# Expert loop rescheduled: second-block selection planned one pair ahead, next-pair gather moved to the second expert, previous-pair output sums moved to the first

A Trainium2 kernel in raw Bass, reviewed for correctness before it was run.

## The reference

~~~python
import math
import jax, jax.numpy as jnp
from jax import lax
import numpy as np
D_MODEL = 1024
BATCH = 1
SEQ = 256
DEPTH = 1
N_META = 16
N_HEADS = 8
HEAD_DIM = 64
ATTN_WIDTH = N_HEADS * HEAD_DIM
IDX_HEADS = 8
IDX_DIM = 64
TOPK_MAX = 256
Q_BLOCK = 64
CONV_CH = 512
CONV_WIDTH = 31
N_BUCKETS = 32
MAX_DISTANCE = 128
N_EXPERTS = 32
TOP_K_EXPERTS = 4
D_FF = 1024
SWIGLU_LIMIT = 7.0
SWIGLU_ALPHA = 1.702
EPS = 1e-6
IDX_SCALE = (IDX_DIM ** -0.5) * (IDX_HEADS ** -0.5)
COL_Q = ATTN_WIDTH
COL_K = ATTN_WIDTH
COL_V = ATTN_WIDTH
COL_IQ = IDX_HEADS * IDX_DIM
COL_IK = IDX_DIM
COL_IW = IDX_HEADS
COL_GLU = 2 * CONV_CH
COL_GATE = 2 * D_MODEL
SPLIT_POINTS = (COL_Q,
                COL_Q + COL_K,
                COL_Q + COL_K + COL_V,
                COL_Q + COL_K + COL_V + COL_IQ,
                COL_Q + COL_K + COL_V + COL_IQ + COL_IK,
                COL_Q + COL_K + COL_V + COL_IQ + COL_IK + COL_IW,
                COL_Q + COL_K + COL_V + COL_IQ + COL_IK + COL_IW + COL_GLU)
IN_COLS = COL_Q + COL_K + COL_V + COL_IQ + COL_IK + COL_IW + COL_GLU + COL_GATE
kernel_name = "hybrid_dsa_conformer_moe_block"
def rmsnorm(x, g):
    xf = x.astype(jnp.float32)
    y = xf * lax.rsqrt(jnp.mean(xf * xf, axis=-1, keepdims=True) + EPS)
    return (y * g.astype(jnp.float32)).astype(x.dtype)
def t5_bucket(n):
    max_exact = N_BUCKETS // 2
    nf = jnp.maximum(n, 1).astype(jnp.float32)
    large = max_exact + (jnp.log(nf / max_exact) / math.log(MAX_DISTANCE / max_exact)
                         * (N_BUCKETS - max_exact)).astype(jnp.int32)
    large = jnp.minimum(large, N_BUCKETS - 1)
    return jnp.where(n < max_exact, n, large)
def sparse_attention(q, k, v, iq, ik, iw, rel_bias, topk):
    B, T = q.shape[0], q.shape[1]
    nb = -(-T // Q_BLOCK)
    Tp = nb * Q_BLOCK
    def to_blocks(a):
        a = jnp.pad(a, [(0, 0), (0, Tp - T)] + [(0, 0)] * (a.ndim - 2))
        return jnp.moveaxis(a.reshape((B, nb, Q_BLOCK) + a.shape[2:]), 1, 0)
    key_pos = jnp.arange(T, dtype=jnp.int32)
    starts = jnp.arange(nb, dtype=jnp.int32) * Q_BLOCK
    gather = jax.vmap(lambda kb, ib: kb[ib])
    def block(args):
        qb, iqb, iwb, start = args
        qpos = start + jnp.arange(Q_BLOCK, dtype=jnp.int32)
        s = jnp.einsum('bqhd,bsd->bqhs', iqb, ik).astype(jnp.float32)
        score = jnp.einsum('bqh,bqhs->bqs', iwb.astype(jnp.float32), jax.nn.relu(s)) * IDX_SCALE
        causal = key_pos[None, :] <= qpos[:, None]
        score = jnp.where(causal[None], score, -jnp.inf)
        _, sel = lax.top_k(score, topk)
        k_sel = gather(k, sel)
        v_sel = gather(v, sel)
        logits = jnp.einsum('bqhd,bqkhd->bhqk', qb, k_sel).astype(jnp.float32) * (HEAD_DIM ** -0.5)
        dist = qpos[None, :, None] - sel
        bias = rel_bias[t5_bucket(jnp.maximum(dist, 0))]
        logits = logits + jnp.moveaxis(bias, 3, 1).astype(jnp.float32)
        logits = jnp.where((dist >= 0)[:, None], logits, -jnp.inf)
        p = jax.nn.softmax(logits, axis=-1).astype(v.dtype)
        return jnp.einsum('bhqk,bqkhd->bqhd', p, v_sel)
    out = lax.map(block, (to_blocks(q), to_blocks(iq), to_blocks(iw), starts))
    out = jnp.moveaxis(out, 0, 1).reshape(B, Tp, N_HEADS * HEAD_DIM)
    return out[:, :T]
def conformer_conv(u, conv_w, conv_b, ln_g, ln_b, w_conv_out):
    a, g = jnp.split(u, 2, axis=-1)
    y = a * jax.nn.sigmoid(g)
    y = lax.conv_general_dilated(y, conv_w[:, None, :].astype(y.dtype), window_strides=(1,),
                                 padding=[(CONV_WIDTH - 1, 0)],
                                 dimension_numbers=('NWC', 'WIO', 'NWC'),
                                 feature_group_count=CONV_CH) + conv_b
    yf = y.astype(jnp.float32)
    mu = jnp.mean(yf, axis=-1, keepdims=True)
    var = jnp.mean(jnp.square(yf - mu), axis=-1, keepdims=True)
    yf = (yf - mu) * lax.rsqrt(var + EPS) * ln_g.astype(jnp.float32) + ln_b.astype(jnp.float32)
    y = jax.nn.silu(yf).astype(u.dtype)
    return y @ w_conv_out
def moe_ffn(h, w_router, b_router, w_ug, b_ug, w_down, b_down):
    B, T, D = h.shape
    hf = h.reshape(B * T, D)
    logits = (hf @ w_router + b_router).astype(jnp.float32)
    vals, idx = lax.top_k(logits, TOP_K_EXPERTS)
    gates = jax.nn.softmax(vals, axis=-1)
    combine = jnp.sum(jax.nn.one_hot(idx, N_EXPERTS, dtype=jnp.float32) * gates[..., None], axis=1)
    def expert(acc, params):
        wug, bug, wd, bd, c = params
        ug = hf @ wug + bug
        gate = jnp.minimum(ug[:, :D_FF], SWIGLU_LIMIT)
        up = jnp.clip(ug[:, D_FF:], -SWIGLU_LIMIT, SWIGLU_LIMIT)
        act = (up + 1.0) * gate * jax.nn.sigmoid(SWIGLU_ALPHA * gate)
        y = act @ wd + bd
        return acc + c[:, None].astype(y.dtype) * y, None
    acc, _ = lax.scan(expert, jnp.zeros_like(hf), (w_ug, b_ug, w_down, b_down, combine.T))
    return acc.reshape(B, T, D)
def setup_inputs(seed: int = 0) -> dict:
    key = jax.random.key(seed)
    ks = jax.random.split(key, 24)
    f32 = jnp.float32
    nrm = lambda k, shape, s: jax.random.normal(k, shape, f32) * s
    return {
        "x": nrm(ks[0], (BATCH, SEQ, D_MODEL), 1.0),
        "meta_tokens": nrm(ks[1], (N_META, D_MODEL), 1.0),
        "rel_bias": nrm(ks[2], (N_BUCKETS, N_HEADS), 0.5),
        "norm_mix": 1.0 + nrm(ks[3], (DEPTH, D_MODEL), 0.02),
        "w_in": nrm(ks[4], (DEPTH, D_MODEL, IN_COLS), D_MODEL ** -0.5),
        "b_gate": nrm(ks[5], (DEPTH, 2 * D_MODEL), 0.1),
        "w_attn_out": nrm(ks[6], (DEPTH, ATTN_WIDTH, D_MODEL), ATTN_WIDTH ** -0.5),
        "conv_w": nrm(ks[7], (DEPTH, CONV_WIDTH, CONV_CH), CONV_WIDTH ** -0.5),
        "conv_b": nrm(ks[8], (DEPTH, CONV_CH), 0.01),
        "conv_ln_g": 1.0 + nrm(ks[9], (DEPTH, CONV_CH), 0.02),
        "conv_ln_b": nrm(ks[10], (DEPTH, CONV_CH), 0.01),
        "w_conv_out": nrm(ks[11], (DEPTH, CONV_CH, D_MODEL), CONV_CH ** -0.5),
        "w_out": nrm(ks[12], (DEPTH, D_MODEL, D_MODEL), D_MODEL ** -0.5),
        "norm_ffn": 1.0 + nrm(ks[13], (DEPTH, D_MODEL), 0.02),
        "w_router": nrm(ks[14], (DEPTH, D_MODEL, N_EXPERTS), D_MODEL ** -0.5),
        "b_router": nrm(ks[15], (DEPTH, N_EXPERTS), 0.01),
        "w_up_gate": nrm(ks[16], (DEPTH, N_EXPERTS, D_MODEL, 2 * D_FF), D_MODEL ** -0.5),
        "b_up_gate": nrm(ks[17], (DEPTH, N_EXPERTS, 2 * D_FF), 0.01),
        "w_down": nrm(ks[18], (DEPTH, N_EXPERTS, D_FF, D_MODEL), D_FF ** -0.5),
        "b_down": nrm(ks[19], (DEPTH, N_EXPERTS, D_MODEL), 0.01),
        "norm_final": 1.0 + nrm(ks[20], (D_MODEL,), 0.02),
    }
def reference(x, meta_tokens, rel_bias, norm_mix, w_in, b_gate, w_attn_out, conv_w, conv_b,
              conv_ln_g, conv_ln_b, w_conv_out, w_out, norm_ffn, w_router, b_router,
              w_up_gate, b_up_gate, w_down, b_down, norm_final):
    B, S, D = x.shape
    topk = min(TOPK_MAX, S // 4)
    meta = jnp.broadcast_to(meta_tokens[None].astype(x.dtype), (B, N_META, D))
    h = jnp.concatenate([meta, x], axis=1)
    T = h.shape[1]
    for l in range(DEPTH):
        hn = rmsnorm(h, norm_mix[l])
        proj = hn @ w_in[l]
        q, k, v, iq, ik, iw, glu_in, gate_in = jnp.split(proj, SPLIT_POINTS, axis=-1)
        q = q.reshape(B, T, N_HEADS, HEAD_DIM)
        k = k.reshape(B, T, N_HEADS, HEAD_DIM)
        v = v.reshape(B, T, N_HEADS, HEAD_DIM)
        iq = iq.reshape(B, T, IDX_HEADS, IDX_DIM)
        y_a = sparse_attention(q, k, v, iq, ik, iw, rel_bias, topk) @ w_attn_out[l]
        y_b = conformer_conv(glu_in, conv_w[l], conv_b[l], conv_ln_g[l], conv_ln_b[l], w_conv_out[l])
        g_a, g_b = jnp.split(jax.nn.sigmoid(gate_in + b_gate[l]), 2, axis=-1)
        h = h + (g_a * y_a + g_b * y_b) @ w_out[l]
        h = h + moe_ffn(rmsnorm(h, norm_ffn[l]), w_router[l], b_router[l], w_up_gate[l],
                        b_up_gate[l], w_down[l], b_down[l])
    return rmsnorm(h, norm_final)[:, N_META:]
_drawn_inputs = setup_inputs
def setup_inputs(seed=0):
    import zlib
    import numpy as np
    out = dict(_drawn_inputs(seed))
    spreads = {}
    factors = {'conv_b': 4.287,
     'conv_ln_g': 3.755,
     'conv_ln_b': 8.0,
     'b_router': 3.087,
     'b_up_gate': 8.0,
     'b_down': 8.0,
     'norm_final': 2.952}
    for name, (base, spread) in spreads.items():
        noise = np.random.default_rng([zlib.crc32(name.encode()), seed]).standard_normal(out[name].shape)
        drawn = base * np.exp(spread * noise) if base else spread * noise
        out[name] = __import__('jax').numpy.asarray(drawn.astype(out[name].dtype))
    for name, factor in factors.items():
        out[name] = (out[name] * factor).astype(out[name].dtype)
    return out
~~~

## The kernel before

This version passed the check below.

Parts that the change does not touch are left out, as marked.

~~~python
from contextlib import ExitStack
import numpy as np
import concourse.bass as bass
from concourse import mybir
F32 = mybir.dt.float32
I32 = mybir.dt.int32
U32 = mybir.dt.uint32
ALU = mybir.AluOpType
ACT = mybir.ActivationFunctionType
AX_X = mybir.AxisListType.X
P = 128
META = 16
D = 1024
KD = D // P
SEQ = 256
QT = SEQ // P
T = META + SEQ
HEADS = 8
DH = 64
HP = HEADS // 2
TOPK = 64
IDX_SCALE = (64 ** -0.5) * (8 ** -0.5)
CH = 512
CT = CH // P
TAPS = 31
NB = 32
E = 32
FF = 1024
CAP = 64
PASS_CAP = 2 * CAP
PASSES = SEQ // PASS_CAP
PAIRS = E // 2
EPS = 1e-6
FAR = -1.0e30
TAKEN = -3.0e38
NTOE = 2 * T - 1
C_Q, C_K, C_V, C_IQ, C_IK, C_IW, C_GLU, C_GATE = 0, 512, 1024, 1536, 2048, 2112, 2120, 3144
UNIT_COLS = 256
SLOT = 2048
KEY0 = [0, META, META + P]
KEYN = [META, P, P]
SEEN = [META + P, T]
FRONT = [("in", C_GLU + CH), ("in", C_GLU), ("in", C_GLU + CH + UNIT_COLS), ("in", C_GLU + UNIT_COLS),
# ... lines 44 to 48 left out
NF = len(FRONT)
UP_UNITS, DOWN_UNITS = KD, FF // P
PAIR_UNITS = 2 * UP_UNITS + DOWN_UNITS
BODY_UNITS = 2 * PAIR_UNITS
RING = 12
assert BODY_UNITS % RING == 0
TURNS = BODY_UNITS // RING
V_MIX, V_FFN, V_CB, V_LG, V_LB, V_BG = 0, 8, 16, 20, 24, 28
V_ROWS = 44
# ... lines 58 to 61 left out
def layer(nc, x, meta, rel_bias, norm_mix, w_in, b_gate, w_attn_out, conv_w, conv_b, ln_g, ln_b,
          w_conv_out, w_out, norm_ffn, w_router, b_router, w_ug, b_ug, w_down, b_down, norm_final,
          bucket_rows, order_rows, out):
    with ExitStack() as ctx:
        def sb(name, shape, dt=F32):
            return ctx.enter_context(nc.sbuf_tensor(name, shape, dt))
        def sem(name):
            return ctx.enter_context(nc.semaphore(name))
# ... lines 70 to 166 left out
        dram_toe = nc.dram_tensor("toeplitz_rows", (P, HEADS, NTOE), F32, kind="Internal").ap()
        ps = [ctx.enter_context(nc.psum_tensor(f"bank{i}", [P, 512], F32)) for i in range(8)]
# ... lines 169 to 282 left out
        NT = len(tiles)
        U_AO, U_CO, U_WO = 21, 23, 25
# ... lines 285 to 289 left out
        CONSTS = 13 + PASSES + 1
# ... lines 291 to 385 left out
        def _(act):
# ... lines 387 to 396 left out
            for i in (2, 0, 1):
                act.wait_ge(x_loaded[i] if i < QT else meta_loaded, 16)
                rows = x_nat[:, i, :] if i < QT else meta_nat[0:META, :]
                n = P if i < QT else META
# ... lines 401 to 418 left out
            def read_tile(n):
# ... lines 420 to 428 left out
                elif kind == "ik" and i == 0:
                    act.wait_ge(pool_done, CONSTS)
                    nc.scalar.copy(ik_half[0:64, 0, :], bank[0:64, 0:T]).then_inc(idx_ready, 1)
                    ins = nc.scalar.copy(iw_t[64:72, :], bank[64:72, META:T])
                elif kind == "ik":
# ... lines 434 to 436 left out
                elif kind == "k":
                    nc.scalar.copy(k_half[0:64, 2 * i, :], bank[0:64, 0:T]).then_inc(idx_ready, 1)
                    ins = nc.scalar.copy(k_half[64:128, 2 * i + 1, :], bank[64:128, 0:T])
                elif kind == "v":
# ... lines 441 to 542 left out
            n_bodies = act.value_load(bodies[0:1, 0:1], min_val=PAIRS // 2,
                                      max_val=PASSES * PAIRS // 2)
            for signal in (sig_ready[1], actt_ready[1], givet_ready[1], y_act, y_more_act):
                act.sem_inc(signal, 1)
            def expert(g, b, e, blocks):
                n = 4 * g + (2 * b + e)
                for q in range(blocks):
                    act.wait_ge(gate_read[q], n + (1 + q))
                    act.wait_ge(act_ready[0], n + (1 + q))
                    act.wait_ge(act_ready[1], n + 1)
# ... lines 553 to 558 left out
                    if (q, e) == (0, 1):
                        act.wait_ge(givet_ps_ready[0], 2 * g + (b + 1))
                        nc.scalar.copy(give_t, up_ps[:, 0:SEQ]).then_inc(givet_ready[0], 1)
                if blocks == 2:
                    act.wait_ge(givet_ps_ready[1], n + 2)
                    nc.scalar.copy(give_more_t[:, e], t1_ps[:, :].rearrange("p (c t) -> p c t", c=2)
                                   ).then_inc(givet_ready[1], 1)
                else:
                    for signal in (sig_ready[1], actt_ready[1], givet_ready[1]):
                        act.wait_ge(signal, n + 1)
                        act.sem_inc(signal, 1)
            with act.Fori(0, n_bodies) as g:
                for b in range(2):
# ... lines 572 to 593 left out
        def _(dve):
# ... lines 595 to 600 left out
            dve.wait_ge(root_ready, 2)
            for signal in (meta_loaded, *x_loaded):
                dve.wait_ge(signal, 16)
            link(nc.vector.reciprocal(stat[:, 6:8], stat[:, 3:5]))
            link(nc.vector.reciprocal(stat[0:META, 8:9], stat[0:META, 5:6]))
            for i in range(3):
                n = P if i < QT else META
                rows = x_nat[:, i, :] if i < QT else meta_nat[0:META, :]
                nc.vector.tensor_scalar(x_scaled[0:n, i, :], rows, stat[0:n, 6 + i:7 + i], None,
                                        ALU.mult).then_inc(scaled_ready, 1)
# ... lines 611 to 629 left out
            for m in range(QT * HEADS):
# ... lines 631 to 635 left out
                nc.vector.scalar_tensor_tensor(
                    out=score[:, i, 0:w], in0=relu[:, m % 2, 0:w], scalar=iw[:, i, h:h + 1],
                    in1=(score if h else seen_bias)[:, i, 0:w], op0=ALU.mult,
                    op1=ALU.add).then_inc(relu_used, 1)
            dve.wait_ge(relu_used, QT * HEADS)
# ... lines 641 to 650 left out
            def convolve():
                for j in range(TAPS):
                    for c in range(CT):
                        src = glu[:, c, META + j:META + j + SEQ]
                        if j == 0:
                            ins = nc.vector.tensor_scalar(conv[:, c, :], src, cw[:, c, 0:1],
                                                          vec[:, V_CB + c:V_CB + c + 1], ALU.mult, ALU.add)
                        else:
                            ins = nc.vector.scalar_tensor_tensor(
                                out=conv[:, c, :], in0=src, scalar=cw[:, c, j:j + 1],
# ... lines 661 to 701 left out
            softmax_scale(1)
            for half in range(2):
                for k in range(KD):
                    n = NT + half * KD + k
                    dve.wait_ge(tile_ready, n + 1)
                    if half == 0:
                        dve.wait_ge(tile_act, NT - 4)
                        nc.vector.tensor_tensor(merged[:, k, :], ps[n % 4][:, 0:SEQ], gates[:, k, :],
                                                ALU.mult).then_inc(tile_dve, 1)
                    else:
                        nc.vector.tensor_tensor(gates[:, KD + k, :], ps[n % 4][:, 0:SEQ],
                                                gates[:, KD + k, :], ALU.mult).then_inc(tile_dve, 1)
# ... lines 714 to 721 left out
            for i in range(QT):
                if i == 0:
                    dve.wait_ge(h2_ps_ready, 1)
                else:
                    dve.wait_ge(unit_used, NF)
                for c in range(2):
# ... lines 728 to 769 left out
            def experts_at(n):
                return [dve.value_load(order_of[0:1, bass.ds(n + e, 1)], min_val=0, max_val=E * PASSES + 1)
                        for e in range(2)]
            def one_hot(experts, q, dst, weighted, signal):
                for i in range(QT):
                    for e in range(2):
                        nc.vector.tensor_scalar(
                            dst[:, i, e * CAP:(e + 1) * CAP], number[:, q * CAP:(q + 1) * CAP],
                            place[:, i, bass.ds(experts[e], 1)],
                            weight[:, i, bass.ds(experts[e], 1)] if weighted else None,
                            ALU.is_equal, *([ALU.mult] if weighted else [])).then_inc(signal, 1)
            def plan_pick(experts, bank):
                one_hot(experts, 0, pick[0], False, pick_ready)
                for e in range(2):
                    nc.vector.tensor_copy(choose[0:E, bank, e * CAP:(e + 1) * CAP],
                                          ident[0:E, bass.ds(experts[e] % E, 1)].broadcast_to([E, CAP])
                                          ).then_inc(pick_ready, 1)
            def copy_picked(dst, q, value):
                dve.wait_ge(gather_ready[q], value)
                for j, src in enumerate((t0_ps, t1_ps)):
                    g_ffn = vec[:, V_FFN + 4 * j:V_FFN + 4 * j + 4].unsqueeze(2).broadcast_to([P, 4, P])
                    nc.vector.tensor_tensor(dst[:, 4 * j:4 * j + 4, :],
                                            src[:, :].rearrange("p (k n) -> p k n", k=4), g_ffn,
                                            ALU.mult).then_inc(picked_ready[q], 1)
            plan_pick([0, 1], 0)
            dve.wait_ge(weight_ps_ready, 1)
            link(nc.vector.tensor_copy(rank[:, 3 * E:3 * E + 1], ps[0][0:E, SEQ:SEQ + 1]))
            per_expert = ps[5][:, QT * E:(QT + 1) * E]
            dve.wait_ge(router_loaded, 48)
            link(nc.vector.scalar_tensor_tensor(out=rank[:, 0:E], in0=ps[5][0:E, QT * E:(QT + 1) * E],
                                                scalar=float(E), in1=rank_rows[:, 0:E],
                                                op0=ALU.mult, op1=ALU.add))
            link(nc.vector.scalar_tensor_tensor(out=rank[:, 3 * E + 1:3 * E + 2], in0=rank[:, 3 * E:3 * E + 1],
                                                scalar=float(E), in1=rank_rows[:, 2 * E + 1:2 * E + 2],
                                                op0=ALU.mult, op1=ALU.add))
            link(nc.vector.tensor_scalar(rank[:, E:2 * E], rank[:, 0:E], rank[:, 3 * E + 1:3 * E + 2], None,
                                         ALU.is_gt))
            link(nc.vector.tensor_reduce(rank[:, 3 * E + 2:3 * E + 3], rank[:, E:2 * E], AX_X, ALU.add))
            nc.vector.tensor_scalar(rank[:, 2 * E:3 * E], rank_rows[:, E:2 * E], rank[:, 3 * E + 2:3 * E + 3],
                                    None, ALU.is_equal).then_inc(rank_ready, 1)
            nc.vector.tensor_copy(combine_t[:], ps[0][0:E, 0:SEQ]).then_inc(ct_ready, 1)
            link(nc.vector.tensor_reduce(counts[:, 0:1], per_expert, AX_X, ALU.max))
            link(nc.vector.tensor_scalar(counts[:, 4:5], counts[:, 0:1], float(PASS_CAP),
                                         float(PAIRS // 2), ALU.is_gt, ALU.mult))
            link(nc.vector.tensor_scalar(bodies[:], counts[:, 4:5], float(PAIRS // 2), None, ALU.add))
            copy_picked(picked[:, 0], 0, 1)
            dve.wait_ge(order_ps_ready, 1)
            for q in range(PASSES):
                link(nc.vector.tensor_scalar(two_blocks[0:1, q * E:(q + 1) * E], ps[4][0:1, E:2 * E],
                                             float(q * PASS_CAP + CAP), None, ALU.is_gt), behind=1)
                link(nc.vector.tensor_scalar(order_of[0:1, q * E + 2:(q + 1) * E], ps[4][0:1, 2:E],
                                             float(q * E), None, ALU.add), behind=1)
            link(nc.vector.memset(counts[:, 7:8], 0.0))
            nc.vector.memset(counts[:, 6:7], 0.0).then_inc(plan_ready, 1)
            for q in range(1, PASSES):
                link(nc.vector.tensor_scalar(place[:, :, q * E:(q + 1) * E], place[:, :, 0:E],
                                             -float(q * PASS_CAP), None, ALU.add), behind=1)
            for q in range(PASSES):
                link(nc.vector.tensor_copy(weight[:, :, q * E:(q + 1) * E], combine_w[:]), behind=1)
            link(nc.vector.memset(counts[:, 7:8], 0.0))
            dve.wait_ge(plan_ready, 1)
            for signal, n in ((pick2_ready, 1), (give2_ready, 1), (picked_ready[1], 1), (gate_read[1], 1),
                              (clipped[0], 2), (clipped[1], 2), (act_ready[0], 1), (act_ready[1], 1),
                              (y_dve, 1), (y_more_dve, 1)):
                dve.sem_inc(signal, n)
            n_bodies = dve.value_load(bodies[0:1, 0:1], min_val=PAIRS // 2,
                                      max_val=PASSES * PAIRS // 2)
            dve.wait_ge(give_zeroed, 4)
            def count_on(signal, before, n):
                dve.wait_ge(signal, before)
                dve.sem_inc(signal, n)
            def expert(g, b, e, blocks, which):
                if blocks == 2:
                    for i in range(QT):
                        for c in range(2):
                            at = c * P + c * CAP
                            expert_at = bass.ds(which, 1)
                            nc.vector.tensor_scalar(
                                give_more[e][:, i, at:at + CAP], number[:, CAP:2 * CAP],
                                place[:, i, expert_at], weight[:, i, expert_at],
                                ALU.is_equal, ALU.mult).then_inc(give2_ready, 1)
                n = 4 * g + (2 * b + e)
                for q in range(blocks):
                    dve.wait_ge(unit_used, g * BODY_UNITS + (NF + b * PAIR_UNITS + (e + 1) * UP_UNITS))
                    gate, lin = ((gate_ps, up_ps), (t0_ps, t1_ps))[q]
                    nc.vector.tensor_scalar(glu_steps[:, 0, :], gate[:, :], 7.0, None,
                                            ALU.min).then_inc(gate_read[q], 1)
                    dve.wait_ge(act_ready[0], n + (1 + q))
                    dve.wait_ge(act_ready[1], n + 1)
# ... lines 859 to 861 left out
                    nc.vector.scalar_tensor_tensor(
                        out=glu_steps[:, 2, :], in0=glu_steps[:, 2, :], scalar=1.0, in1=glu_steps[:, 0, :],
                        op0=ALU.add, op1=ALU.mult).then_inc(clipped[q], 1)
                    dve.wait_ge(clipped[q], 2 * n + 4)
                    dve.wait_ge(sig_ready[q], n + (1 + q))
                    nc.vector.tensor_tensor(glu_steps[:, 3, :], glu_steps[:, 2, :], glu_steps[:, 1, :],
                                            ALU.mult).then_inc(act_ready[q], 1)
                if blocks == 1:
                    count_on(give2_ready, 4 * n + 1, 4)
                    count_on(gate_read[1], n + 1, 1)
                    count_on(clipped[1], 2 * n + 2, 2)
                    count_on(act_ready[1], n + 1, 1)
            with dve.Fori(0, n_bodies) as g:
                for b in range(2):
                    two = [dve.value_load(two_blocks[0:1, bass.ds(4 * g + (2 * b + e), 1)], min_val=0, max_val=1)
                           for e in range(2)]
                    now, then = experts_at(4 * g + 2 * b), experts_at(4 * g + (2 * b + 2))
                    with dve.If(two[0] + two[1] > 0):
                        one_hot(now, 1, pick[1], False, pick2_ready)
                        copy_picked(picked2, 1, 2 * g + (b + 2))
                    with dve.Else():
                        count_on(pick2_ready, 8 * g + (4 * b + 1), 4)
                        count_on(picked_ready[1], 4 * g + (2 * b + 1), 2)
                    one_hot(now, 0, give, True, pick_ready)
                    plan_pick(then, 1 - b)
                    for e in range(2):
                        with dve.If(two[e] > 0):
                            expert(g, b, e, 2, now[e])
                        with dve.Else():
                            expert(g, b, e, 1, now[e])
                        if e == 0:
                            copy_picked(picked[:, 1 - b], 0, 2 * g + (b + 2))
                    dve.wait_ge(unit_used, g * BODY_UNITS + (NF + (b + 1) * PAIR_UNITS))
                    nc.vector.tensor_copy(y_pair[:, 512:1024], t1_ps[:, :]).then_inc(y_dve, 1)
                    with dve.If(two[1] > 0):
                        nc.vector.tensor_copy(y_more[:, 1, :], up_ps[:, :]).then_inc(y_more_dve, 1)
                    with dve.Else():
                        count_on(y_more_dve, 2 * g + (b + 1), 1)
            dve.wait_ge(combined, 1)
            for i in range(QT):
                for c in range(2):
                    part = h2[:, i, c * 512:(c + 1) * 512]
                    nc.vector.tensor_tensor(part, acc[2 * i + c][:, :], part, ALU.add).then_inc(sum_ready, 1)
            dve.wait_ge(fin_root, 1)
            nc.vector.reciprocal(stat[:, 6:8], stat[:, 8:10]).then_inc(sum_ready, 1)
            dve.wait_ge(sum_ready, 5)
            dve.wait_ge(gfin_loaded, 16)
            for i in range(QT):
                nc.vector.scalar_tensor_tensor(out=x_nat[:, i, :], in0=h2[:, i, :], scalar=stat[:, 6 + i:7 + i],
                                               in1=gfin, op0=ALU.mult, op1=ALU.mult).then_inc(fin_ready, 1)
        @block.tensor
        def _(pe):
# ... lines 914 to 936 left out
            def project(n):
                kind, i, u, c = tiles[n]
                if n >= 4:
                    pe.wait_ge(*read_by(n - 4))
                bank = ps[n % 4]
                if kind == "v":
                    ws = [front_unit(u + j, UNIT_COLS) for j in range(2)]
                    for j, w in enumerate(ws):
                        for k in range(KD):
                            ins = mm(bank[0:KEYN[i], j * UNIT_COLS:(j + 1) * UNIT_COLS],
                                     hn[:, k, KEY0[i]:KEY0[i] + KEYN[i]], w[:, k, :],
                                     start=(k == 0), stop=(k == KD - 1))
                elif kind == "ik":
                    w = front_unit(u, C_GLU - C_IK)
                    rows = slice(0, 72) if i == 0 else slice(64, 128)
                    cols = slice(0, 72) if i == 0 else slice(0, 64)
                    for k in range(KD):
                        ins = mm(bank[rows, 0:T], w[:, k, cols], hn[:, k, :], start=(k == 0), stop=(k == KD - 1))
                else:
                    w = front_unit(u, UNIT_COLS)
                    t0 = 0 if kind in ("g", "a", "k") else META
                    for k in range(KD):
                        ins = mm(bank[:, 0:T - t0], w[:, k, c:c + P], hn[:, k, t0:T],
                                 start=(k == 0), stop=(k == KD - 1))
                ins.then_inc(tile_ready, 1)
                nxt = tiles[n + 1][2] if n + 1 < NT else U_AO
                if nxt != u:
                    pe.wait_ge(tile_ready, n + 1)
# ... lines 965 to 1017 left out
            def attend(i):
                r0 = 0 if i == 0 else 5
                pe.wait_ge(prob_ready, i + 1)
                pe.wait_ge(logit_ready, QT * HEADS)
                r = r0
                for s in range(2 + i):
                    for half in range(2):
                        if r >= 4:
                            pe.wait_ge(attn_copied, r - 3)
                        for j in range(4):
                            ins = nc.tensor.transpose(
                                ps[4 + r % 4][0:KEYN[s], j * P:(j + 1) * P],
                                probs[i][:, 4 * half + j, KEY0[s]:KEY0[s] + KEYN[s]], ident[:])
                        ins.then_inc(attn_ps_ready, 1)
                        r += 1
                pe.wait_ge(attn_copied, r)
                bank = ps[4 + r % 4]
                for h in range(HEADS):
                    for s in range(2 + i):
                        ins = mm(bank[(h % 2) * DH:(h % 2 + 1) * DH, (h // 2) * P:(h // 2 + 1) * P],
                                 v_sb[0:KEYN[s], s, h * DH:(h + 1) * DH], probs_t[0:KEYN[s], s, h, :],
                                 start=(s == 0), stop=(s == 1 + i))
                ins.then_inc(attn_ps_ready, 1)
            attend(0)
            attend(1)
            for half, (u, src) in enumerate(((U_AO, attn), (U_CO, conv))):
                ws = [front_unit(u + j, D, 2) for j in range(2)]
                if half == 0:
                    pe.wait_ge(attn_copied, 12)
                else:
                    pe.wait_ge(conv_out_ready, 1)
                for k in range(KD):
                    n = NT + half * KD + k
                    pe.wait_ge(*read_by(n - 4))
                    for q in range(4):
                        ins = mm(ps[n % 4][:, 0:SEQ], ws[q // 2][:, q % 2, k * P:(k + 1) * P], src[:, q, :],
                                 start=(q == 0), stop=(q == 3))
                    ins.then_inc(tile_ready, 1)
                pe.wait_ge(tile_ready, NT + (half + 1) * KD)
                pe.sem_inc(unit_used, 2)
            pe.wait_ge(attn_copied, 12)
            ws = [front_unit(U_WO + j, D, 2) for j in range(KD // 2)]
            for i in range(QT):
                for k in range(KD):
                    if i == 0:
                        pe.wait_ge(merged_ready, 2 * (k + 1))
                    for c in range(2):
                        ins = mm(ps[4 + 2 * i + c][:, :], merged[:, k, i * P:(i + 1) * P],
                                 ws[k // 2][:, k % 2, c * 512:(c + 1) * 512], start=(k == 0), stop=(k == KD - 1))
                    if i == 1 and k % 2:
                        ins.then_inc(unit_used, 1)
                    elif k == KD - 1:
                        ins.then_inc(h2_ps_ready, 1)
            for i in range(QT):
# ... lines 1072 to 1074 left out
                for k in range(KD):
                    c0 = (k % 2) * SEQ + i * P
                    ins = nc.tensor.transpose(ps[k // 2][:, c0:c0 + P], h_scaled[:, i, k * P:(k + 1) * P],
                                              ident[:])
                    if i == 1 and k % 2:
                        ins.then_inc(hst_ready, 1)
            pe.wait_ge(router_loaded, 48)
# ... lines 1082 to 1087 left out
            for i in range(QT):
                o = ps[4][:, i * E:(i + 1) * E]
                mm(o, ones[0:1, :], br_sb[:], start=True, stop=False)
                if i == 0:
                    pe.wait_ge(rpart_copied, 1)
                    pe.wait_ge(fold_ready, 1)
                ins = mm(o, rpart[:, i * P:(i + 1) * P], fold[:], start=False, stop=True)
            ins.then_inc(rlog_ready, 1)
            pe.wait_ge(choice_ready, 1)
            mm(ps[5][:, 0:E], before[:], chosen[:, 0, :], start=True, stop=True)
            mm(ps[5][:, E:2 * E], ones[:], chosen[:, 0, :], start=True, stop=False)
            mm(ps[5][:, E:2 * E], before[:], chosen[:, 1, :], start=False, stop=True)
            mm(ps[5][:, 2 * E:3 * E], ones[:], chosen[:, 0, :], start=True, stop=False)
            mm(ps[5][:, 2 * E:3 * E], ones[:], chosen[:, 1, :], start=False, stop=True).then_inc(place_ps_ready, 1)
            pe.wait_ge(weight_ready, 1)
            for i in range(QT):
# ... lines 1104 to 1107 left out
            def gather(q):
                for k in range(KD):
                    for i in range(QT):
                        ins = mm((t0_ps, t1_ps)[k // 4][:, (k % 4) * P:(k % 4 + 1) * P],
                                 h_scaled[:, i, k * P:(k + 1) * P], pick[q][:, i, :],
                                 start=(i == 0), stop=(i == QT - 1))
                ins.then_inc(gather_ready[q], 1)
# ... lines 1115 to 1123 left out
            for i in range(QT):
                for c in range(2):
                    mm(acc[2 * i + c][:, :], combine_t[:, i * P:(i + 1) * P], bd_sb[:, c * 512:(c + 1) * 512],
                       start=True, stop=False, skip_group_check=True)
            for signal in (gather_ready[1], actt_ps_ready[1], givet_ps_ready[1]):
                pe.sem_inc(signal, 1)
            pe.wait_ge(plan_ready, 1)
            n_bodies = pe.value_load(bodies[0:1, 0:1], min_val=PAIRS // 2,
                                     max_val=PASSES * PAIRS // 2)
            def unit(g, b, j):
                u = NF + b * PAIR_UNITS + j
                pe.wait_ge(slot_loaded[slot_of(u)], g * (16 * TURNS) + 16 * (loads_before(u) + 1))
                return ring[:, slot_of(u), :]
            def count_on(signal, before):
                pe.wait_ge(signal, before)
                pe.sem_inc(signal, 1)
            def add_outputs(n):
                for i, c in [(i, c) for i in range(QT) for c in range(2)][slice(0, 3) if n == 3 else slice(3, 4)]:
                    ins = mm(acc[2 * i + c][:, :], give_t[:, i * P:(i + 1) * P],
                             y_pair[:, c * 512:(c + 1) * 512], start=False, stop=False, skip_group_check=True)
                return ins
            def expert(g, b, e, blocks):
                n = 4 * g + (2 * b + e)
                pe.wait_ge(clipped[0], 2 * n + 2)
                if e == 1 and blocks == 2:
                    pe.wait_ge(actt_ready[1], n + 1)
                    pe.wait_ge(givet_ready[1], n + 1)
                    pe.wait_ge(picked_ready[0], 4 * g + (2 * b + 4))
                outs = [(q, c, ((gate_ps, up_ps), (t0_ps, t1_ps))[q][c // 2], c % 2)
                        for q in range(blocks) for c in range(4)]
                for q, c, bank, half in outs[::-1]:
                    if e == 1 and (q, c) == (0, 1):
                        pe.wait_ge(actt_ready[0], n)
                    mm(bank[half * CAP:(half + 1) * CAP, :], choose[0:E, b, e * CAP:(e + 1) * CAP],
                       bu_sb[:, c * 512:(c + 1) * 512], start=True, stop=False)
                for k in range(UP_UNITS):
                    w = unit(g, b, e * UP_UNITS + k)
                    for q, c, bank, half in outs:
                        tokens = (picked[:, b], picked2)[q]
                        ins = mm(bank[half * CAP:(half + 1) * CAP, :], tokens[:, k, e * CAP:(e + 1) * CAP],
                                 w[:, c * 512:(c + 1) * 512], start=False, stop=(k == UP_UNITS - 1))
                    ins.then_inc(unit_used, 1)
                if e == 1:
                    add_outputs(3)
                def transpose_act(q):
                    pe.wait_ge(act_ready[q], n + 2)
                    for j in range(4):
                        ins = nc.tensor.transpose((gate_ps, t0_ps)[q][:, j * P:(j + 1) * P],
                                                  glu_steps[:, 3, j * P:(j + 1) * P], ident[:])
                    ins.then_inc(actt_ps_ready[q], 1)
                def transpose_give():
                    add_outputs(1)
                    for i in range(QT):
                        ins = nc.tensor.transpose(up_ps[:, i * P:(i + 1) * P], give[:, i, :], ident[:])
                    ins.then_inc(givet_ps_ready[0], 1)
                if blocks == 2:
                    transpose_act(0)
                    if e == 1:
                        transpose_give()
                    pe.wait_ge(clipped[1], 2 * n + 4)
                if e == 0:
                    pe.wait_ge(pick_ready, 20 * g + (6 + 10 * (b + 1)))
                    gather(0)
                if blocks == 1:
                    transpose_act(0)
                    if e == 1:
                        transpose_give()
                    count_on(actt_ps_ready[1], n + 1)
                    count_on(givet_ps_ready[1], n + 1)
                else:
                    if e == 0:
                        pe.wait_ge(picked_ready[0], 4 * g + (2 * b + 4))
                    transpose_act(1)
                    pe.wait_ge(give2_ready, 4 * n + 5)
                    for c in range(2):
                        for i in range(QT):
                            ins = nc.tensor.transpose(t1_ps[:, c * SEQ + i * P:c * SEQ + (i + 1) * P],
                                                      give_more[e][:, i, c * P:(c + 1) * P], ident[:])
                    ins.then_inc(givet_ps_ready[1], 1)
            def down(g, b, more):
                if more:
                    pe.wait_ge(givet_ready[0], 2 * g + (b + 1))
                for f in range(DOWN_UNITS):
                    if f % 2 == 0:
                        both = [unit(g, b, 2 * UP_UNITS + f + e).rearrange("p (f n) -> p f n", f=2)
                                for e in range(2)]
                    for c, bank in enumerate((t0_ps, t1_ps)):
                        for e in range(2):
                            ins = mm(bank[e * CAP:(e + 1) * CAP, :], act_t[0][:, e, f, :],
                                     both[e][:, f % 2, c * 512:(c + 1) * 512],
                                     start=(f == 0), stop=(f == DOWN_UNITS - 1))
                    for e in more:
                        bank = (gate_ps, up_ps)[e]
                        for c in range(2):
                            ins = mm(bank[c * CAP:(c + 1) * CAP, :], act_t[1][:, e, f, :],
                                     both[e][:, f % 2, c * 512:(c + 1) * 512],
                                     start=(f == 0), stop=(f == DOWN_UNITS - 1))
                    if f % 2:
                        ins.then_inc(unit_used, 2)
                if not more:
                    pe.wait_ge(givet_ready[0], 2 * g + (b + 1))
                for e in more:
                    pe.wait_ge((y_more_act, y_more_dve)[e], 2 * g + (b + 2))
                    for i in range(QT):
                        for c in range(2):
                            ins = mm(acc[2 * i + c][:, :], give_more_t[:, e, c, i * P:(i + 1) * P],
                                     y_more[:, e, :], start=False, stop=False, skip_group_check=True)
            with pe.Fori(0, n_bodies) as g:
                for b in range(2):
                    two = [pe.value_load(two_blocks[0:1, bass.ds(4 * g + (2 * b + e), 1)], min_val=0, max_val=1)
                           for e in range(2)]
                    for signal in (y_act, y_dve, y_more_act, y_more_dve):
                        pe.wait_ge(signal, 2 * g + (b + 1))
                    with pe.If(two[0] + two[1] > 0):
                        pe.wait_ge(pick2_ready, 8 * g + (4 * b + 5))
                        gather(1)
                        pe.wait_ge(picked_ready[1], 4 * g + (2 * b + 3))
                    with pe.Else():
                        count_on(gather_ready[1], 2 * g + (b + 1))
                    pe.wait_ge(picked_ready[0], 4 * g + (2 * b + 2))
                    for e in range(2):
                        with pe.If(two[e] > 0):
                            expert(g, b, e, 2)
                        with pe.Else():
                            expert(g, b, e, 1)
                    pe.wait_ge(actt_ready[0], 4 * g + (2 * b + 2))
                    pe.wait_ge(actt_ready[1], 4 * g + (2 * b + 3))
                    pe.wait_ge(givet_ready[1], 4 * g + (2 * b + 3))
                    pe.wait_ge(picked_ready[0], 4 * g + (2 * b + 4))
                    which = two[0] + 2 * two[1]
                    with pe.If(which < 2):
                        with pe.If(which < 1):
                            down(g, b, [])
                        with pe.Else():
                            down(g, b, [0])
# ... lines 1259 to 1266 left out
            pe.wait_ge(y_dve, 2 * n_bodies + 1)
            add_outputs(3)
            add_outputs(1).then_inc(combined, 1)
def bucket_rows():
    j = np.arange(NTOE)
# ... lines 1272 to 1296 left out
def kernel(**inputs):
# ... lines 1298 to 1303 left out
    whole = ("meta_tokens", "rel_bias", "norm_final")
    nc = bacc.Bacc("TRN2", target_bir_lowering=False, num_devices=1)
    arrays, args = {}, []
    for name in order:
        v = a[name] if name in whole else a[name][0]
        arrays["in_" + name] = v
        args.append(nc.dram_tensor("in_" + name, v.shape, F32, kind="ExternalInput").ap())
    arrays["in_bucket_rows"] = bucket_rows()
    args.append(nc.dram_tensor("in_bucket_rows", (NB + 1, NTOE), F32, kind="ExternalInput").ap())
    arrays["in_order_rows"] = order_rows()
    args.append(nc.dram_tensor("in_order_rows", (E, 2 * E + 2), F32, kind="ExternalInput").ap())
    args.append(nc.dram_tensor("out", (SEQ, D), F32, kind="ExternalOutput").ap())
# ... lines 1316 to 1319 left out
~~~

## The change

The change shortens the wait at the start of each expert pair. The one-hot `pick[1]` for a pair's second block is now built one pair early, beside `plan_pick`, so that `gather(1)` can start at once. While `picked2` is copied out, TensorE already issues the first expert's bias matmuls, and the `picked_ready[1]` wait moves down to where it is needed. The previous pair's `add_outputs` fills the first expert's idle time, and the gather for the next pair fills the second expert's.

~~~diff
--- before.py
+++ after.py
@@ -791,8 +791,9 @@
                     nc.vector.tensor_tensor(dst[:, 4 * j:4 * j + 4, :],
                                             src[:, :].rearrange("p (k n) -> p k n", k=4), g_ffn,
                                             ALU.mult).then_inc(picked_ready[q], 1)
             plan_pick([0, 1], 0)
+            one_hot([0, 1], 1, pick[1], False, pick2_ready)
             dve.wait_ge(weight_ps_ready, 1)
             link(nc.vector.tensor_copy(rank[:, 3 * E:3 * E + 1], ps[0][0:E, SEQ:SEQ + 1]))
             per_expert = ps[5][:, QT * E:(QT + 1) * E]
             dve.wait_ge(router_loaded, 48)
@@ -827,9 +828,9 @@
             for q in range(PASSES):
                 link(nc.vector.tensor_copy(weight[:, :, q * E:(q + 1) * E], combine_w[:]), behind=1)
             link(nc.vector.memset(counts[:, 7:8], 0.0))
             dve.wait_ge(plan_ready, 1)
-            for signal, n in ((pick2_ready, 1), (give2_ready, 1), (picked_ready[1], 1), (gate_read[1], 1),
+            for signal, n in ((give2_ready, 1), (picked_ready[1], 1), (gate_read[1], 1),
                               (clipped[0], 2), (clipped[1], 2), (act_ready[0], 1), (act_ready[1], 1),
                               (y_dve, 1), (y_more_dve, 1)):
                 dve.sem_inc(signal, n)
             n_bodies = dve.value_load(bodies[0:1, 0:1], min_val=PAIRS // 2,
@@ -876,21 +877,20 @@
                     two = [dve.value_load(two_blocks[0:1, bass.ds(4 * g + (2 * b + e), 1)], min_val=0, max_val=1)
                            for e in range(2)]
                     now, then = experts_at(4 * g + 2 * b), experts_at(4 * g + (2 * b + 2))
                     with dve.If(two[0] + two[1] > 0):
-                        one_hot(now, 1, pick[1], False, pick2_ready)
                         copy_picked(picked2, 1, 2 * g + (b + 2))
                     with dve.Else():
-                        count_on(pick2_ready, 8 * g + (4 * b + 1), 4)
                         count_on(picked_ready[1], 4 * g + (2 * b + 1), 2)
                     one_hot(now, 0, give, True, pick_ready)
                     plan_pick(then, 1 - b)
+                    one_hot(then, 1, pick[1], False, pick2_ready)
                     for e in range(2):
                         with dve.If(two[e] > 0):
                             expert(g, b, e, 2, now[e])
                         with dve.Else():
                             expert(g, b, e, 1, now[e])
-                        if e == 0:
+                        if e == 1:
                             copy_picked(picked[:, 1 - b], 0, 2 * g + (b + 2))
                     dve.wait_ge(unit_used, g * BODY_UNITS + (NF + (b + 1) * PAIR_UNITS))
                     nc.vector.tensor_copy(y_pair[:, 512:1024], t1_ps[:, :]).then_inc(y_dve, 1)
                     with dve.If(two[1] > 0):
@@ -1147,52 +1147,58 @@
                 pe.wait_ge(clipped[0], 2 * n + 2)
                 if e == 1 and blocks == 2:
                     pe.wait_ge(actt_ready[1], n + 1)
                     pe.wait_ge(givet_ready[1], n + 1)
-                    pe.wait_ge(picked_ready[0], 4 * g + (2 * b + 4))
                 outs = [(q, c, ((gate_ps, up_ps), (t0_ps, t1_ps))[q][c // 2], c % 2)
                         for q in range(blocks) for c in range(4)]
-                for q, c, bank, half in outs[::-1]:
+                for q, c, bank, half in (outs if e == 0 else outs[::-1]):
                     if e == 1 and (q, c) == (0, 1):
                         pe.wait_ge(actt_ready[0], n)
+                    if e == 0 and (q, c) == (1, 0):
+                        pe.wait_ge(picked_ready[1], 4 * g + (2 * b + 3))
                     mm(bank[half * CAP:(half + 1) * CAP, :], choose[0:E, b, e * CAP:(e + 1) * CAP],
                        bu_sb[:, c * 512:(c + 1) * 512], start=True, stop=False)
+                if e == 0 and blocks == 1:
+                    pe.wait_ge(picked_ready[1], 4 * g + (2 * b + 3))
                 for k in range(UP_UNITS):
                     w = unit(g, b, e * UP_UNITS + k)
                     for q, c, bank, half in outs:
                         tokens = (picked[:, b], picked2)[q]
                         ins = mm(bank[half * CAP:(half + 1) * CAP, :], tokens[:, k, e * CAP:(e + 1) * CAP],
                                  w[:, c * 512:(c + 1) * 512], start=False, stop=(k == UP_UNITS - 1))
                     ins.then_inc(unit_used, 1)
-                if e == 1:
+                if e == 0:
                     add_outputs(3)
                 def transpose_act(q):
                     pe.wait_ge(act_ready[q], n + 2)
                     for j in range(4):
                         ins = nc.tensor.transpose((gate_ps, t0_ps)[q][:, j * P:(j + 1) * P],
                                                   glu_steps[:, 3, j * P:(j + 1) * P], ident[:])
                     ins.then_inc(actt_ps_ready[q], 1)
                 def transpose_give():
-                    add_outputs(1)
                     for i in range(QT):
                         ins = nc.tensor.transpose(up_ps[:, i * P:(i + 1) * P], give[:, i, :], ident[:])
                     ins.then_inc(givet_ps_ready[0], 1)
                 if blocks == 2:
                     transpose_act(0)
-                    if e == 1:
+                    if e == 0:
+                        add_outputs(1)
+                    else:
                         transpose_give()
                     pe.wait_ge(clipped[1], 2 * n + 4)
-                if e == 0:
+                if e == 1:
                     pe.wait_ge(pick_ready, 20 * g + (6 + 10 * (b + 1)))
                     gather(0)
                 if blocks == 1:
                     transpose_act(0)
-                    if e == 1:
+                    if e == 0:
+                        add_outputs(1)
+                    else:
                         transpose_give()
                     count_on(actt_ps_ready[1], n + 1)
                     count_on(givet_ps_ready[1], n + 1)
                 else:
-                    if e == 0:
+                    if e == 1:
                         pe.wait_ge(picked_ready[0], 4 * g + (2 * b + 4))
                     transpose_act(1)
                     pe.wait_ge(give2_ready, 4 * n + 5)
                     for c in range(2):
@@ -1234,11 +1240,10 @@
                            for e in range(2)]
                     for signal in (y_act, y_dve, y_more_act, y_more_dve):
                         pe.wait_ge(signal, 2 * g + (b + 1))
                     with pe.If(two[0] + two[1] > 0):
-                        pe.wait_ge(pick2_ready, 8 * g + (4 * b + 5))
+                        pe.wait_ge(pick2_ready, 8 * g + (4 * b + 4))
                         gather(1)
-                        pe.wait_ge(picked_ready[1], 4 * g + (2 * b + 3))
                     with pe.Else():
                         count_on(gather_ready[1], 2 * g + (b + 1))
                     pe.wait_ge(picked_ready[0], 4 * g + (2 * b + 2))
                     for e in range(2):
~~~

## The check

The check is the build for the chip, then a run in the instruction-level simulator with its race detector on. The run must end, and the outputs must be finite and agree with the reference within bounds. The ways it can end:

A. it passes
B. a data race: two accesses to the same memory (SBUF, PSUM or DRAM) that nothing orders, a PSUM bank conflict among them
C. a semaphore race: a wait that different increments can meet, or an increment or clear that is not ordered with a wait and can change what the wait sees
D. deadlock or hang: instructions wait on each other for ever, whether the build finds the cycle, the simulator stops, or the run times out
E. NaN or inf turns up in an output or on the way
F. wrong values: finite, but they differ from the reference by more than the check allows
G. a read of memory that was never written or still holds another tile's data, or an access out of bounds
H. the build refuses the kernel: no space, an operand or instruction that the hardware rules do not allow, or a check of the builder such as low-precision accumulation
I. the chip stops the program with an error

## The review, before the run

Let t = 2g+b be the trip and n = 2t+e the expert. Each pair falls into a case [two0, two1].

**`pick2_ready`.** The prologue `one_hot` gives 4 and each trip adds 4. The wait `8 * g + (4 * b + 4)` is 4(t+1), so the count is exact. The dropped initial increment matches the dropped +1.

**`pick[1]` reuse.** The rewrite follows `copy_picked(picked2, 1, ...)`, which waits for `gather_ready[1]` ≥ t+2. If both experts are light, nobody reads `pick[1]`, and VectorE's later waits on `clipped` separate its two writes. This assumes in-order completion on that engine. Safe.

**`picked_ready[1]`.** It is 1+2(t+1) = 2t+3 on both VectorE branches. Both paths of e == 0 now wait for that before the k loop. On trip 0 this also puts the earlier `add_outputs(3)` behind VectorE's `give_zeroed` wait.

**`add_outputs` at e == 0.** `y_act` and `y_dve` were awaited at the top of the trip, and `givet_ready[0]` in the previous `down`. `give_t` is overwritten only after this trip's `transpose_give`. Safe.

**`give`.** For e == 1 with two blocks, `transpose_give` now precedes the `pick_ready` wait. The `act_ready[0]` wait in `transpose_act(0)` comes from a later VectorE instruction, so in-order completion covers it.

**`pick[0]`, `choose`, `picked`.** `gather_ready[0]` ≥ t+2 is awaited before the next `plan_pick`. `picked_ready[0]` ≥ 2t+4 is awaited before `down` overwrites t0/t1. Safe.

**Deadlock.** In [0,1] and [1,1], TensorE waits for `picked_ready[0]` after `gather(0)`. VectorE reaches that copy once its e == 1 expert ends. That needs `sig_ready[1]`, which needs only transposes already issued. No cycle.

**`t0_ps` and `t1_ps` under the moved `gather(0)`.**
- [0,0]: the last readers are the previous pair's y copies, already awaited. Safe.
- [0,1] and [1,1]: e == 1 starts with waits on `actt_ready[1]` and `givet_ready[1]` ≥ n+1. `clipped[1]` ≥ 2n+4 then covers VectorE's reads before `gather(0)`. Safe.
- [1,0]: expert 0 ends with `transpose_act(1)` into `t0_ps` and the `give_more` transposes into `t1_ps`. ScalarE copies these out, the last being `nc.scalar.copy(give_more_t[:, e], t1_ps...)`, which raises `givet_ready[1]`.
  - Expert 1 then runs with `blocks == 1`, so it skips the guard `if e == 1 and blocks == 2`.
  - Before `gather(0)` it waits only on `clipped[0]` ≥ 2n+2, `actt_ready[0]` ≥ n, weight slots and `pick_ready`.
  - `clipped[0]` and `pick_ready` come from VectorE before ScalarE's copy. `actt_ready[0]` signals the first block's copy, and ScalarE reads `t1_ps` only after its q loop.
  - `transpose_act(0)`, whose `act_ready[0]` wait would imply ScalarE had moved on, comes after `gather(0)` on this path. The `actt_ready[1]`/`givet_ready[1]` waits before `down` come later still.
  - TensorE's write is therefore unordered with ScalarE's read of the same bank. The Trainium skill's PSUM page says that such accesses must be guarded by bank and quadrant. The old code gathered at e == 0, before these transposes.

Eight units of up-projection lie between, so the copy has probably finished and the values would be right. A happens-before detector still objects.

**Does [1,0] occur?** A two-block expert needs more than 64 of 256 tokens, against a mean of 32. The enlarged `conv_ln_g` gives SiLU a positive mean, so all tokens share a component. That shifts router logits by about 0.4 per expert, which suggests about three heavy experts. The `is_gt` count suggests a descending ranking after fixed pair 0; the table that places the ranks is in lines not shown. A heavy expert placed ahead of a light one in its pair gives a [1,0] pair; a heavy expert 0 beside a light expert 1 is another. This is likely but not certain.

**Shapes and numerics.** `one_hot(then, 1, ...)` uses the same `place` columns that `plan_pick(then, ...)` already reads. The order of sums into `acc` is unchanged. Any aliasing of `pick[1]` in lines not shown is unchecked.

Least trust: `gather(0)` at e == 1 with one block after a two-block expert 0.

A 0.29, B 0.59, C 0.03, D 0.03, E 0.01, F 0.02, G 0.02, H 0.01, I 0.00
Forecast: B.

## The result

The version failed with a data race.

~~~text
PsumBankConflict: PSUM bank conflict (core 0): PE WRITE(bank6) and the earlier Activation READ(bank6) both use PSUM bank 6, partitions 0-31, and nothing orders them: the earlier instruction is Activation instruction #156 and engine PE is only synchronized with Activation instructions through #155. Two engines may not access one 2048-byte PSUM bank within the same 32-partition quadrant at the same time, reads included and whether or not their bytes overlap (here partitions 0-127 on Activation and 0-127 on PE): the bank is one single-ported RAM per partition and the hardware does not arbitrate. On trn2 the NEFF runs to completion and NRT reports TRAINIUM_NC_ERROR_TYPE_PSUM_COLLISION (NRT_EXEC_COMPLETED_WITH_ERR, code 1004), a colliding read can return corrupted data and a colliding Activation or DVE write is mostly dropped; measured for every pairing of a PE write, an Activation read or write and a DVE read or write in one block, clean across quadrants and across banks. Order the two with a semaphore wait, or put them on different banks. (neuron-cc's scheduler fences such pairs, in a pass concourse does not run; Tile serializes the accesses to each PSUM bank.)
Prior Instruction I-1393 : ACT TensorCopy wait:S[actt_ps_ready_2]>=R[Activation_tmp_1386] out=[dt.float32@prob_region_set+2048:[[3328, 128], [64, 4], [256, 2], [1, 64]]] in=[dt.float32@bank6_set:[[512, 128], [1, 512]]]  update:S[actt_ready_2]++1
Current Instruction I-4312 :  PE Matmult wait:S[pick_ready]>=R[PE_tmp_4309] out=[dt.float32@bank6_set:[[512, 128], [1, 128]]] in=[dt.float32@iq_region_set:[[1568, 128], [1, 128]], dt.float32@gate_region_set:[[4096, 128], [1, 128]]] start_tensor_calc=True stop_tensor_calc=False tile_size=(128, 128) tile_position=(0, 0) 
~~~

## The repair

A later version passed the same check. Against the failing version:

~~~diff
--- before.py
+++ after.py
@@ -1180,18 +1180,20 @@
                     ins.then_inc(givet_ps_ready[0], 1)
                 if blocks == 2:
                     transpose_act(0)
                     if e == 0:
                         add_outputs(1)
                     else:
                         transpose_give()
                     pe.wait_ge(clipped[1], 2 * n + 4)
                 if e == 1:
+                    pe.wait_ge(actt_ready[1], n + 1)
+                    pe.wait_ge(givet_ready[1], n + 1)
                     pe.wait_ge(pick_ready, 20 * g + (6 + 10 * (b + 1)))
                     gather(0)
                 if blocks == 1:
                     transpose_act(0)
                     if e == 0:
                         add_outputs(1)
                     else:
                         transpose_give()
                     count_on(actt_ps_ready[1], n + 1)
~~~

## Why

**The fault.** The change moved `gather(0)` from `e == 0` to `e == 1`, where one path has no wait for ScalarE's reads of `t0_ps` and `t1_ps`.

**Reading the message.**
- The PE instruction waits on `pick_ready`, writes 128 columns from the start of bank 6, and has start set and stop clear. That is the first matmul of `gather(0)` (k = 0, i = 0), so bank 6 is `t0_ps`.
- The Activation instruction waits on `actt_ps_ready_2`, reads all 512 columns of bank 6 and raises `actt_ready_2`. Only `transpose_act(1)` puts activations into `t0_ps`, so this is the copy of a second block's transposes that raises `actt_ready[1]`.

**Which path.** `actt_ready[1]` starts at 1 and gains 1 per expert.
- Copies of earlier pairs are covered by `pe.wait_ge(actt_ready[1], 4 * g + (2 * b + 3))` before `down`.
- With two blocks at `e == 1`, the guard `if e == 1 and blocks == 2` waits for `actt_ready[1]` and `givet_ready[1]` at `n + 1`, which covers expert 0.
- What remains is a pair whose expert 0 has two blocks and whose expert 1 has one.

On that path TensorE's order is:
1. Expert 0 ends with `transpose_act(1)` into `t0_ps` and the `give_more` transposes into `t1_ps`. ScalarE then copies both out.
2. Expert 1 skips the guard. It waits on `clipped[0]`, on `actt_ready[0]` at `n`, on weight slots and on `pick_ready`.
3. `gather(0)` writes `t0_ps`.
4. `transpose_act(0)` waits on `act_ready[0]`.

None of the waits in step 2 covers the copy. VectorE raises this trip's `pick_ready` before its expert branches. `clipped[0]` is a VectorE signal of expert 0's first block, and `actt_ready[0]` signals the first block's copy. Step 4 would cover it, because VectorE needs expert 1's `sig_ready[0]`, but it comes after the gather.

TensorE had already waited on `act_ready[1]`, which follows `sig_ready[1]`. So "only synchronized with Activation instructions through #155" fits #155 being the second block's sigmoid and #156 the copy. The lines that would prove this are left out.

The old code gathered at `e == 0`, before expert 0's second-block transposes. A one-block expert 1 then touched neither bank and needed no guard.

**The repair.** It adds two waits before the gather at `e == 1`.
- `pe.wait_ge(actt_ready[1], n + 1)` removes the reported conflict, since `n + 1` is reached when expert 0's copy completes.
- `pe.wait_ge(givet_ready[1], n + 1)` orders ScalarE's later read of `t1_ps`, which `gather(0)` overwrites from k = 4. The run stopped before it could report that pair.

This is a cure: TensorE now waits for completion of the two reads. With two blocks the new waits repeat the guard and change nothing. With a one-block expert 0, ScalarE's `sem_inc` calls supply the counts. The `pick_ready` and `gather(0)` lines in the hunk are unchanged context.

**Not to do with it.** The passing run keeps the early `pick[1]` planning, the later `picked_ready[1]` wait and the moved `add_outputs` as they were.

**Not settled.** The message does not give the trip or the expert pair. Whether the `givet_ready[1]` wait alone would pass, ScalarE's copies being in order, was not run.

## On a chip

It can do harm only if a copy has not finished when the gather writes its bank. A copy that came after the write would read gathered tokens in place of its own data. For an overlap, the skill's PSUM page says that a TensorE write beside a ScalarE read in one bank and quadrant raises `PSUM_COLLISION` (status 1004) and that colliding reads mostly get wrong data, which here would spoil the second block's activations. Eight units of up-projection lie between the transposes and the gather, so the copy has probably finished by then, but nothing guarantees it. No chip run is shown.

## The review in hindsight

The forecast was right, and for the right cause. The deciding step was to split the moved `gather(0)` by the four block cases and ask, for each, which wait covers ScalarE's reads. "Expert 1 then runs with `blocks == 1`, so it skips the guard `if e == 1 and blocks == 2`" found the open path. The review then closed the possible side routes one by one: `clipped[0]`, `pick_ready`, `actt_ready[0]`, and `act_ready[0]` coming too late.

One difference of emphasis, not an error: it put the weight on the `t1_ps` copy that raises `givet_ready[1]`, which is unordered too. The tool named the `t0_ps` copy that raises `actt_ready[1]`. `gather` picks `(t0_ps, t1_ps)[k // 4]`, so `t0_ps` is written first and its conflict is met first. The review's text covers both banks and names both missing waits.

It called the heavy-then-light pair "likely but not certain". The reported conflict shows that it occurred; the estimate of about three heavy experts remains unconfirmed.

## What to carry to other kernels

When work that writes a PSUM bank moves to another place in a loop body, list the bank's readers on the other engines again and find a wait for each at the new place, on every branch. A guard under a condition such as `blocks == 2` holds only on the paths that take that branch; work moved in behind it that runs on the other paths too may need the same waits unconditionally. A wait that comes later in program order does not help, nor does long work in between: the detector asks for an ordering, and the PSUM page asks for semaphore guards by bank and quadrant.
